# A change to a kernel

A Trainium2 kernel in raw Bass. Each change is traced through the code before it is run; then its result is given, and at the end why.

## The inputs

From the reference program:

~~~python
D_MODEL = 1024
BATCH = 1
SEQ = 256
DEPTH = 1
CHUNK = 64
HEAD_DIM = 64
N_BRANCH = 4
BRANCH_WIDTH = D_MODEL // N_BRANCH
CONV_WIDTH = 3
SC_WIDTH = BRANCH_WIDTH
SB_HEADS = BRANCH_WIDTH // HEAD_DIM
SB_WIDTH = SB_HEADS * HEAD_DIM
SB_BLOCK = 128
RW_HEADS = BRANCH_WIDTH // HEAD_DIM
RW_WIDTH = RW_HEADS * HEAD_DIM
RW_DECAY_LORA = 64
RW_A_LORA = 64
RW_GATE_LORA = 128
RW_GN_EPS = 64e-5
RW_DECAY_SCALE = math.exp(-0.5)
SG_GROUPS = 4
SG_WIDTH = BRANCH_WIDTH
SG_GROUP_WIDTH = SG_WIDTH // SG_GROUPS
SG_CHUNK = 128
D_FF = ((8 * D_MODEL // 3 + 127) // 128) * 128
RMS_EPS = 1e-6
LN_EPS = 1e-5
SC_OFF = 0
SB_OFF = SC_OFF + 3 * SC_WIDTH
RW_OFF = SB_OFF + 3 * SB_WIDTH
RW_COLS = 3 * RW_WIDTH + RW_DECAY_LORA + RW_A_LORA + RW_GATE_LORA
SG_OFF = RW_OFF + RW_COLS
GATE_OFF = SG_OFF + 2 * SG_WIDTH
IN_COLS = GATE_OFF + N_BRANCH * D_MODEL
DEPTH_2 = 2
N_A = DEPTH_2 // 2
N_B = DEPTH_2 - N_A
MIX_WIDTH = D_MODEL
MEM_LEN = 256
MEM_HEADS = 4
SWA_KV_HEADS = 4
EPS = 1e-6
def setup_inputs(seed=0):
    out = dict(first_inputs(seed))
    for name, value in second_inputs(seed + 1).items():
        if name != "x":
            out[name + "_2"] = value
    return out
def setup_inputs(seed=0):
    import zlib
    import numpy as np
    out = dict(_drawn_inputs(seed))
    spreads = {}
    factors = {'gate_b': 3.319,
     'rw_w2': 3.731,
     'rw_a0': 6.818,
     'rw_k_k': 8.0,
     'rw_k_a': 6.116,
     'rw_gn_g': 6.726,
     'rw_gn_b': 8.0,
     'sg_ln_g': 8.0,
     'sg_ln_b': 29.939,
     'sg_b': 5.686,
     'norm_mix_2': 4.231,
     'pool_scale_2': 4.195,
     'kv_norm_2': 8.0,
     'k_norm_2': 21.74,
     'q_norm_2': 22.258,
     'mem_norm_2': 8.0,
     'mem_q_norm_2': 8.0,
     'mem_k_norm_2': 8.0,
     'sinks_2': 64.0,
     'norm_mlp_2': 5.162}
    for name, (base, spread) in spreads.items():
        noise = np.random.default_rng([zlib.crc32(name.encode()), seed]).standard_normal(out[name].shape)
        drawn = base * np.exp(spread * noise) if base else spread * noise
        out[name] = jnp.asarray(drawn.astype(out[name].dtype))
    for name, factor in factors.items():
        out[name] = (out[name] * factor).astype(out[name].dtype)
    return out
~~~

## The kernel

This version passes the check below. Parts that the changes do not touch are left out, as marked.

~~~python
import math
from contextlib import ExitStack
import numpy as np
import concourse.bass as bass
from concourse import mybir
F32 = mybir.dt.float32
F32R = mybir.dt.float32r
BF16 = mybir.dt.bfloat16
ALU = mybir.AluOpType
ACT = mybir.ActivationFunctionType
AX_X = mybir.AxisListType.X
P = 128
T = 256
D = 1024
KT = D // P
BW = 256
DFF1 = ((8 * D // 3 + 127) // 128) * 128
FT1 = DFF1 // P
# ... lines 19 to 24 stand in the diff
QH, KVH = 12, 4
PG, PGW = 4, 96
LN2 = math.log(2.0)
_ORDER = [("rw", 4), ("sc", 3), ("sg", 2), ("sb", 3),
          ("gate0", 4), ("out0", 1), ("gate1", 4), ("out1", 1), ("gate2", 4), ("out2", 1),
          ("gate3", 4), ("out3", 1), ("wo", 4), ("ffn", 3 * NI1),
          ("mkv0", 2), ("in0q", 1), ("in0m", 4), ("wout0", 4), ("ffn0", 2 * NI2),
          ("mkv1", 2), ("kv", 2), ("in1", 4), ("wout1", 4), ("ffn1", 2 * NI2)]
PAN = {}
_at = 0
for _n, _c in _ORDER:
    PAN[_n] = _at
    _at += _c
NPAN = _at
NARROW = PAN["in0m"]
_PCOLS = [("mix_g", 8), ("gate_b", 32), ("sc_w", 6), ("mu", 8), ("w0", 2), ("a0", 2), ("k_k", 2),
          ("k_a", 2), ("r_k", 2), ("gn_g", 2), ("gn_b", 2), ("ln_g", 2), ("ln_b", 2), ("ffn_g", 8),
          ("conv", 6 * FT1), ("fin_g", 8), ("mix2_g", 16), ("pool_s", 6), ("kv_g", 8), ("k_g", 1),
          ("q_g", 1), ("mem_g", 16), ("mq_g", 2), ("mk_g", 2), ("mlp_g", 16), ("sinks", 12)]
PC = {}
_at = 0
for _n, _c in _PCOLS:
    PC[_n] = _at
    _at += _c
NPC = _at
_CCOLS = [("ident", 128), ("ones", 128), ("bones", 128), ("suffix", 128), ("strict", 128),
          ("incl", 128), ("dist", 384), ("count", 64), ("eps", 8)]
CC = {}
_at = 0
for _n, _c in _CCOLS:
    CC[_n] = _at
    _at += _c
NCC = _at
EPS6, EPS5, EPSG, KKB, ONE = range(5)
LEVELS = (1, 2, 4, 8, 16, 32, 64)
def shape_constants():
    c = np.zeros((P, NCC), np.float32)
    r = np.arange(P)
    def put(name, a):
        c[:, CC[name]:CC[name] + a.shape[1]] = a
    put("ident", np.eye(P))
    put("ones", np.ones((P, P)))
    put("bones", (r[:, None] // 64 == r[None, :] // 64) * 1.0)
    put("suffix", (r[:, None] >= r[None, :]) * 1.0)
    put("strict", (r[:, None] < r[None, :]) * 1.0)
    put("incl", (r[:, None] <= r[None, :]) * 1.0)
    key = np.arange(2 * P)[None, :]
    own = r[:, None] - r[None, :]
    both = r[:, None] + P - key
    put("dist", np.concatenate([np.where(own >= 0, -own, -1e32),
                                np.where((both >= 0) & (both < P), -both, -1e32)], 1))
    t = np.arange(16)
    put("count", np.tile(np.concatenate([1.0 / np.minimum(t + 1, w) for w in (2, 4, 8, 16)])[None], (P, 1)))
    e = np.zeros((P, 8))
    e[:, EPS6], e[:, EPS5], e[:, EPSG], e[:, KKB], e[:, ONE] = 1e-6, 1e-5, 64e-5, 10 * LN2, 1.0
    put("eps", e)
    lv = np.zeros((P, len(LEVELS), P), np.float32)
    for i, b in enumerate(LEVELS):
        lv[:, i] = ((r[:, None] // (2 * b) == r[None, :] // (2 * b)) & (r[:, None] % (2 * b) < b)
                    & (r[None, :] % (2 * b) >= b))
    return c, lv
def build(nc, A):
    ctx = ExitStack()
    sems = {}
    def S(name):
        if name not in sems:
            sems[name] = ctx.enter_context(nc.semaphore(name))
        return sems[name]
    base = 16512
    top = [base]
    def place(name, shape, dt=F32, at=None):
        size = int(np.prod(shape[1:])) * (2 if dt == BF16 else 4)
# ... lines 97 to 192 left out
    ht = place("ht", [P, 2, T])
    hmax = place("hmax", [P, 3, 24])
    wmax = place("wmax", [P, 3, 24])
    mat_end = top[0]
    pm0 = place("pm0", [P, 8, T], at=at16)
    ptm0 = place("ptm0", [P, 4, 2, T], at=at16 + 8 * K)
    top[0] = l0
    zp = place("zp", [PGW, 8, T + 16])
    s2 = place("s2", [PGW, 8, T + 16])
    s4 = place("s4", [PGW, 8, T + 16])
    top[0] = mat_end
    qs = place("qs", [P, 6, T])
    ks = place("ks", [P, 2, T])
    ksw = place("ksw", [P, 2, T])
    vs = place("vs", [P, 2, T])
    vsn = place("vsn", [P, 2, T])
    ss = place("ss", [P, QH, 3 * P])
    pt = place("pt", [P, 8, 3 * P], at=at16)
    pm1 = place("pm1", [P, 8, T], at=h_end["vsn"])
    ptm1 = place("ptm1", [P, 4, 2, T], at=at16)
    wk2 = place("wk2", [P, KT, T], at=h_end["zp"])
    G = [nc.alloc_psum_tensor(f"G{i}", [P, 2, T], F32) for i in range(2)]
    DB = [nc.alloc_psum_tensor(f"D{i}", [P, 2, T], F32) for i in range(4)]
    M = [nc.alloc_psum_tensor(f"M{i}", [P, 2, T], F32) for i in range(2)]
    GR = [G[0], G[1], M[0]]
    def c(name, lo=0, n=P, rows=slice(0, P)):
        return cst[rows, CC[name] + lo:CC[name] + lo + n]
    def eps(i):
        return cst[:, CC["eps"] + i:CC["eps"] + i + 1]
    def pcol(name, i=0, rows=slice(0, P)):
        return par[rows, PC[name] + i:PC[name] + i + 1]
    def four(h):
        return h.rearrange("p j (c t) -> p (j c) t", c=2)
    def flat(bank):
        return bank[:, :, :].rearrange("p a b -> p (a b)")
    class Pan:
        def __init__(self, p, it=0, step=0):
            self.p0 = p
            self.p, self.slot, self.turn = p + it * step, p % SLOTS, p // SLOTS + it * (step // SLOTS)
    def reach(eng, sem, value):
        if not (isinstance(value, int) and value <= 0):
            eng.wait_ge(S(sem), value)
    class Own:
        def __init__(self, eng, sem):
            self.eng, self.sem, self.n = eng, S(sem), 0
        def __call__(self, ins):
            ins.then_inc(self.sem, 1)
            self.n += 1
            self.eng.wait_ge(self.sem, self.n)
    WHAT = {}
    for name, n in _ORDER:
        for i in range(n):
            WHAT[PAN[name] + i] = (name, i)
    OUTS = ("out0", "out1", "out2", "out3")
    W = [("norm", 0)] + [("panel", PAN["rw"] + i) for i in range(4)]
    W += [("rw_low",), ("panel", PAN["sc"]), ("rw_gates",), ("panel", PAN["sc"] + 1), ("rw_cum",),
          ("panel", PAN["sc"] + 2), ("panel", PAN["sg"]), ("rw_key",), ("panel", PAN["sg"] + 1), ("rw_mix",),
          ("panel", PAN["sb"]), ("sg_gelu",), ("panel", PAN["sb"] + 1), ("rw_turn",), ("sc",),
          ("panel", PAN["sb"] + 2), ("sg_mean",)]
    rw = [("rw_prod", i) for i in range(4)] + [("inv_first",)]
    for l in range(1, len(LEVELS)):
        rw += [("inv_t", l), ("inv_x", l)]
    rw += [("rw_rhs", 0), ("rw_sol", 0), ("rw_state",), ("rw_rhs", 1), ("rw_sol", 1), ("rw_out",),
           ("rw_gn1",), ("rw_gn2",)]
    sbs = [[("sg_turn",)], [("sg_mix",), ("sb_turn",)]]
    for h in range(4):
        sbs += [[("sb_z", h), ("sb_e", h)], [("sb_q", h), ("sb_a", h)], [("sb_o", h)]]
    fill = []
    for b in range(4):
        fill += [("panel", PAN[f"gate{b}"] + i) for i in range(4)] + ([("panel", PAN[f"out{b}"])] if b < 3 else [])
    slots = []
    for f in fill:
# ... lines 265 to 281 stand in the diff
    W += [("panel", PAN["mkv0"]), ("root", 2), ("final_norm",), ("parts", 3)]
    W += [("panel", PAN["mkv0"] + 1), ("panel", PAN["in0q"]), ("hn", 0), ("turn_mv", 0), ("mem_norm", 1), ("root", 3),
          ("read", PAN["in0q"])]
    W += [("panel", PAN["in0m"]), ("hn", 1), ("panel", PAN["in0m"] + 1), ("score_m", 0),
          ("panel", PAN["in0m"] + 2),
          ("turn_p", 0), ("panel", PAN["in0m"] + 3), ("pv_m", 0), ("pool_mm",)]
    W += [("panel", PAN["wout0"] + i) for i in range(4)] + [("parts", 4), ("ffn", 1), ("parts", 5)]
    W += [("panel", PAN["mkv1"]), ("panel", PAN["mkv1"] + 1), ("root", 5),
          ("panel", PAN["kv"]), ("parts5b",), ("panel", PAN["kv"] + 1), ("hn", 2), ("turn_mv", 1),
          ("panel", PAN["in1"]), ("hn", 3), ("swap_k",), ("turn_v",), ("panel", PAN["in1"] + 1), ("hn", 4),
          ("panel", PAN["in1"] + 2), ("hn", 5), ("score_m", 1), ("panel", PAN["in1"] + 3), ("hn", 6), ("turn_p", 1),
          ("hn", 7), ("score_s", 0), ("exp_s", 0), ("score_s", 1), ("soft_s", 0), ("pv_m", 1), ("exp_s", 1),
          ("score_s", 2), ("soft_s", 1), ("pv_s", 0), ("pv_s", 1), ("exp_s", 2), ("pv_s", 2), ("pv_s", 3),
          ("soft_s", 2), ("pv_s", 4), ("pv_s", 5)]
    W += [("panel", PAN["wout1"] + i) for i in range(4)] + [("parts", 6), ("ffn", 2), ("store",)]
    RES = ("wo", "wout0", "wout1")
    FF = [(NI1, 2, PAN["ffn"], 1), (NI2, 1, PAN["ffn0"], 3), (NI2, 1, PAN["ffn1"], 5)]
    XLN = {"rw": 4, "wo": 8, "ffn": 12, "in0q": 16, "wout0": 20, "ffn0": 24, "kv": 28, "wout1": 32, "ffn1": 36}
    RESN = {"wo": 0, "wout0": 3, "wout1": 5}
    FRES = [1, 4, 6]
    SCALED = ("in0q", "in0m", "kv", "in1")
    gbank, gread = {}, {}
    reads = {"g_act": 0, "g_scaled": 0}
    use = 0
    for step in W:
        if step[0] == "panel":
            if WHAT[step[1]][0] in OUTS:
                use += 4
            elif WHAT[step[1]][0] not in RES:
                gbank[step[1]] = use % 2
                sem = "g_scaled" if WHAT[step[1]][0] in SCALED else "g_act"
                reads[sem] += 1
                gread[step[1]] = (sem, reads[sem])
                use += 1
    def projected(eng, name, i):
        sem, count = gread[PAN[name] + i]
        eng.wait_ge(S(sem), count)
    def walk(eng, handlers):
        for step in W:
            if step[0] in handlers:
                handlers[step[0]](*step[1:])
    def ffn_walk(eng, f, up, down, done=None):
        ni, nu, p0, _ = FF[f]
        body = 3
        up(0, [Pan(p0 + u) for u in range(nu)], 0)
        def pair(i, it, step):
            at = p0 + nu + i * (nu + 1)
            idx = i + it * body
            up(idx + 1, [Pan(at + u, it, step) for u in range(nu)], i + 1)
            down(idx, Pan(at + nu, it, step), i, False)
        pair(0, 0, 0)
        n = (ni - 3) // body
        with eng.Fori(0, n) as it:
            for u in range(body):
                pair(1 + u, it, body * (nu + 1))
        if done is not None:
            done[0] = p0 + nu + (1 + n * body) * (nu + 1) + 2
        for i in range(1 + n * body, ni - 1):
            pair(i, 0, 0)
        down(ni - 1, Pan(p0 + ni * (nu + 1) - 1), ni - 1, True)
    block = ctx.enter_context(nc.Block())
    @block.sync
    def _(sp):
        def load(pan, src, width=PT * P):
            if not (isinstance(pan.p, int) and pan.p < SLOTS):
                sp.wait_ge(S("w_lo"), pan.p - SLOTS + 1)
            sp.dma_start(raw[:, pan.slot, 0:width], src).then_inc(S(f"w_land{pan.slot}"), 16)
        def run(lo, hi, skip):
            n = (hi - lo) // SLOTS
            with sp.Fori(0, n) as it:
                for u in range(SLOTS):
                    load(Pan(lo + u, it, SLOTS), A["wall"][bass.ds(it * SLOTS + (lo + u - skip), 1), :, :]
# ... lines 354 to 370 left out
    def _(pool):
# ... lines 372 to 389 left out
        def sc():
            projected(pool, "sc", 2)
            own(tt(ucv[:, :, 2:T + 2], z_sc[:, 2:4, :], z_sc[:, 4:6, :], ALU.mult))
            for i, tap in enumerate((ycv[:, :, :], z_sc[:, 2:4, :], z_sc[:, 4:6, :])):
# ... lines 394 to 407 left out
    def _(pe):
# ... lines 409 to 416 left out
        def tile3(out, pan, q, width, hi, lo, start, stop, skip=False):
# ... lines 418 to 428 left out
        def first_panel(out, pan, count):
            order = {XLN["wout0"]: (3, 2, 1, 0), XLN["wout1"]: (3, 0, 1, 2)}.get(count, (0, 1, 2, 3))
            for at, i in enumerate(order):
# ... lines 432 to 446 left out
        def begin(p):
            panel(p, (0,))
        def panel(p, ns=(0, 1)):
            name, i = WHAT[p]
# ... lines 451 to 455 left out
            if name in OUTS:
# ... lines 457 to 675 left out
        def ffn(f):
            ni, nu, p0, r0 = FF[f]
            ring = G if nu == 2 else GR
            for b in ("G0", "G1", "M0", "D0", "D1", "D2", "D3"):
                free(b)
            def up(j, pans, js):
                for u, pan in enumerate(pans):
                    pe.wait_ge(S("w_lo"), pan.p + 1)
                    if js >= nu % 2 + 1:
                        pe.wait_ge(S(f"up_read{f}"), nu * (j - 1) + u + 1 if nu == 2 else j - 1)
                    bank = ring[u if nu == 2 else js % 3]
                    if pan.p0 == p0 and isinstance(pan.p, int) and pan.p == p0:
                        ins = first_panel(bank, pan, XLN[WHAT[p0][0]])
# ... lines 689 to 691 left out
                    if isinstance(j, int) and j == 0 and f:
                        norm_stat(2 * f + 2)
            def down(i, pan, js, last):
                pe.wait_ge(S("w_lo"), pan.p + 1)
                pe.wait_ge(S(f"hid{f}"), nu * i + nu)
                for n in range(8):
                    for q in range(2):
                        ins = tile3(DB[n // 2][:, n % 2, :], pan, 2 * n + q, P, hh[:, js % 3, q, :],
                                    hl[:, js % 3, q, :], js == 0 and n % 2 == 0 and q == 0, last and q == 1, skip=True)
# ... lines 701 to 704 left out
            n = ni * nu
# ... lines 706 to 765 left out
        def pool_mm():
# ... lines 767 to 769 left out
            for n, g in enumerate((3, 2, 1, 0)):
# ... lines 771 to 817 left out
        walk(pe, {"begin": begin, "norm": norm_stat, "root": norm_stat, "panel": panel,
# ... lines 819 to 822 left out
                  "sg_var": lambda: sg_sum(sgn, "sg_v", ("sg_sq", 1)),
# ... lines 824 to 835 left out
    def _(act):
# ... lines 837 to 854 left out
        def split(pan):
            w = PT * (PGW if isinstance(pan.p, int) and NARROW <= pan.p < NARROW + 4 else P)
            act.wait_ge(S(f"w_land{pan.slot}"), 16 * (pan.turn + 1))
            if not (isinstance(pan.p, int) and pan.p < SLOTS):
                act.wait_ge(S("pe_panel"), pan.p - SLOTS + 1)
            signal(fn(whi[:, pan.slot, 0:w], raw[:, pan.slot, 0:w], ACT.Copy), "w_hi")
        def split_to(p):
            while done[0] < min(p, NPAN):
                split(Pan(done[0]))
                done[0] += 1
# ... lines 865 to 900 left out
        def norm(n):
            squares(n)
            root(n)
            if n == 0:
                split_to(1)
# ... lines 906 to 926 left out
        def panel(p):
            split_to(p + 3)
            name, i = WHAT[p]
            if name in RES + OUTS + SCALED:
# ... lines 931 to 949 left out
            if name == "rw":
# ... lines 951 to 1011 left out
        def rw_gn1():
            act.wait_ge(S("rw_yc"), 1)
            signal(fn(ysq[:], y[:], ACT.Square), "rw_ysq")
        def rw_gn2():
            act.wait_ge(S("rw_var"), 1)
            own(ln(yr[:], DB[3][:, :, :], bias=eps(EPSG), scale=1.0 / 64))
            signal(fn(yr[:], yr[:], ACT.Exp, scale=-0.5), "rw_rs")
            act.wait_ge(S("rw_fin"), 1)
            act.wait_ge(S("pe_panel"), PAN["out1"] + 1)
            signal(fn(hh1[:, 1, :, :], y[:], ACT.Copy), "branch_h")
        def sc():
            act.wait_ge(S("sc_y"), 1)
            signal(fn(hh1[:, 0, :, :], ycv[:], ACT.Copy), "branch_h")
        def sg_gelu():
            projected(act, "sg", 1)
            signal(fn(sgt[:], z_sg[:], ACT.Square), "sg_z2")
            act.wait_ge(S("sg_z3"), 1)
            tables("exp_and_others")
            signal(fn(sgt[:], sgt[:], ACT.Tanh, scale=math.sqrt(2.0 / math.pi)), "sg_e")
        def sg_mean():
            act.wait_ge(S("sg_c"), 1)
            signal(fn(sgn[:], sgv[:], ACT.Square), "sg_sq")
        def sg_var():
            act.wait_ge(S("sg_v"), 1)
            act.wait_ge(S("nrm"), 4)
            own(ln(rstd[:], DB[3][:, 0, :], bias=eps(EPS5), scale=1.0 / BW))
            signal(fn(rstd[:], rstd[:], ACT.Exp, scale=-0.5), "sg_rs")
        def sg_turn():
            act.wait_ge(S("sg_turned"), 1)
            signal(fn(sgn[:], DB[3][:, :, :], ACT.Copy), "sg_vn")
        def sg_mix():
            act.wait_ge(S("sg_y"), 1)
            signal(fn(hh1[:, 1, :, :], z_sg[:, 0:2, :], ACT.Copy), "branch_h")
        def sb_turn():
            act.wait_ge(S("sb_turned"), 1)
            act.wait_ge(S("rw_kt"), 1)
            signal(fn(sbv[:], DB[1][:, :, :], ACT.Copy), "sb_vn")
        def sb_e(h):
            act.wait_ge(S("sb_zp"), h + 1)
            if h == 0:
                act.wait_ge(S("sg_mixed"), 1)
            else:
                act.wait_ge(S("sb_att"), h)
            signal(fn(z3[:], flat(DB[0])[:, 0:3 * P], ACT.Copy, scale=0.125), "sb_zs")
            act.wait_ge(S("sb_abs"), h + 1)
            own(fn(l3[:], l3[:], ACT.Exp))
            signal(ln(l3[:], l3[:], bias=eps(ONE)), "sb_ln")
        def sb_a(h):
            act.wait_ge(S("sb_arg"), h + 1)
            signal(fn(z3[:], z3[:], ACT.Exp), "sb_exp")
        def sb_o(h):
            j, o = h // 2, 64 * (h % 2)
            act.wait_ge(S("sb_op"), h + 1)
            ins = fn(z_sb[o:o + 64, j, :], flat(DB[0])[o:o + 64, 0:T], ACT.Copy)
            signal(ins, "sb_out")
            if h == 3:
                act.wait_ge(S("sb_out"), 4)
                act.wait_ge(S("pe_panel"), PAN["out0"] + 1)
                signal(fn(hh1[:, 0, :, :], z_sb[:, 0:2, :], ACT.Copy), "branch_h")
        def merge_split():
            act.wait_ge(S("pe_panel"), PAN["gate3"] + 4)
            for i in range(4):
                act.wait_ge(S("merged"), 8 + i + 1)
                signal(fn(xh[:, 2 * i:2 * i + 2, :], merged[:, 2 * i:2 * i + 2, :], ACT.Copy, scale=0.5),
                       "xh")
        def ffn(f):
            ni, nu, p0, _ = FF[f]
            def high_hid(j, u, js):
                act.wait_ge(S("prod"), 2 * j + u + 1)
                if u == 0 and js >= 2:
                    act.wait_ge(S("pe_panel"), p0 + 2 * nu + (j - 3) * (nu + 1) + 1)
# ... lines 1083 to 1090 stand in the diff
                            act.wait_ge(S("zeros2"), 1)
                        if js >= 1:
                            act.wait_ge(S("prod"), 2 * j + u - 1)
                        fn(upad[:, u, :, 2:T + 2], G[u][:, :, :], ACT.Copy)
                        for s_ in range(2):
                            w2 = par[:, bass.ds(2 * j + (PC["conv"] + 2 * 2 * FT1 + s_ * FT1 + u), 1)]
                            ins = fn(cv[:, u, s_, :], G[u][:, s_, :], ACT.Copy, scale=w2)
                        signal(ins, f"up_read{f}")
                        if u:
                            high_hid(j, 0, js)
                        act.wait_ge(S("conv"), 2 * j + u + 1)
                        signal(fn(sgm[:, u, :], cv[:, u, 0, :], ACT.Tanh, scale=0.5), "silu_e")
                    else:
                        if js == 0:
                            root(2 * f + 2)
                        act.wait_ge(S(f"up_read{f}"), j + 1)
                        if js >= 2:
                            act.wait_ge(S(f"hid{f}"), j - 1)
                        fn(hid[:, js % 3, :, :], rel[:, js % 3, :, :], ACT.Square)
                        if js >= 2:
                            act.wait_ge(S("pe_panel"), p0 + 2 * nu + (j - 3) * (nu + 1) + 1)
                        signal(fn(hh[:, js % 3, :, :], rel[:, js % 3, :, :], ACT.Square), f"hid_h{f}")
                if nu == 2 and js == 0:
                    high_hid(0, 1, 0)
            def down(i, pan, js, last):
                tail = isinstance(i, int) and i == ni - 2
                if not tail:
                    more(pan, 2)
                if nu == 2 and not last:
                    high_hid(i + 1, 1, js + 1)
                if tail:
                    more(pan, 2)
            def more(pan, ahead):
                q = Pan(pan.p0 + ahead)
                if isinstance(pan.p, int):
                    split_to(pan.p + ahead + 1)
                else:
                    q.p = pan.p + ahead
                    q.turn = pan.turn + (pan.p0 + ahead) // SLOTS - pan.p0 // SLOTS
                    split(q)
            if nu == 2:
                tables("exp_and_others")
            ffn_walk(act, f, up, down, done)
            tables("natural_log_exp_and_others")
        def mem_stat():
            for i in range(4):
                act.wait_ge(S("ld_mem"), 16)
                signal(fn(mwk[:, 2 * i:2 * i + 2, :], mem[:, 2 * i:2 * i + 2, :], ACT.Square), "mem_sq")
            act.wait_ge(S("mem_st"), 1)
            own(ln(mrstd[:], M[1][:, 0, :], bias=eps(EPS6), scale=1.0 / D))
            signal(fn(mrstd[:], mrstd[:], ACT.Exp, scale=-0.5), "mem_rs")
        def mem_norm(l):
            act.wait_ge(S("mem_n"), l + 1)
            high_m(l + 1, mwk)
        def hn(i):
            src, _, _, need = HEADS[i]
            projected(act, *need)
            if i:
                act.wait_ge(S("hn_ss"), i)
            signal(fn(hsq[:], src if i > 4 else src[:], ACT.Square), "hn_sq")
            act.wait_ge(S("hn_ss"), i + 1)
            if i:
                act.wait_ge(S("hn"), i)
            own(ln(hy[:], M[1][:, :, :], bias=eps(EPS6), scale=1.0 / 64))
            signal(fn(hy[:], hy[:], ACT.Exp, scale=-0.5), "hn_y")
        def turn_mv(l):
            act.wait_ge(S("mv_t"), l + 1)
            signal(fn(mvn[:], M[0][:, :, :], ACT.Copy), "mvn")
        def turn_v():
            act.wait_ge(S("vs_t"), 1)
            signal(fn(vsn[:], M[0][:, :, :], ACT.Copy), "vsn")
# ... lines 1162 to 1178 left out
        def pool_mm():
            act.wait_ge(S("pe_panel"), PAN["in0m"] + 4)
            for n, i in enumerate((2, 1, 0)):
# ... lines 1182 to 1185 left out
        def exp_s(g):
            act.wait_ge(S("ws_max"), g + 1)
            own(fn(wmax[:, 0, 8 * g:8 * g + 8], wmax[:, 0, 8 * g:8 * g + 8], ACT.Exp))
            for h in range(4 * g, 4 * g + 4):
                for b, (lo, hi) in enumerate(((0, P), (P, 3 * P))):
# ... lines 1191 to 1206 left out
        walk(act, {"norm": norm, "squares": squares, "root": root, "parts": parts, "parts5b": parts5b, "panel": panel,
# ... lines 1208 to 1210 left out
                   "sg_gelu": sg_gelu, "sg_mean": sg_mean, "sg_var": sg_var, "sg_turn": sg_turn,
# ... lines 1212 to 1216 left out
    def _(dve):
# ... lines 1218 to 1225 left out
        def split(pan):
            w = PT * (PGW if isinstance(pan.p, int) and NARROW <= pan.p < NARROW + 4 else P)
            dve.wait_ge(S("w_hi"), pan.p + 1)
            signal(tt(wlo[:, pan.slot, 0:w], raw[:, pan.slot, 0:w], f32(whi[:, pan.slot, 0:w]), SUB), "w_lo")
        def split_to(p):
            while done[0] < min(p, NPAN):
                split(Pan(done[0]))
                done[0] += 1
        def newton(y, a, n, bias, tmp, read=None):
            own(tt(tmp, y, y, MUL))
            ins = stt(tmp, a, n * bias, tmp, ADD, MUL)
            if read is None:
                own(ins)
            else:
                signal(ins, read[0])
                dve.wait_ge(S(read[0]), read[1])
            own(ts(tmp, tmp, -0.5 / n, 1.5, MUL, ADD))
            own(tt(y, y, tmp, MUL))
        def low(k, i, src):
            dve.wait_ge(S("xh"), k)
            signal(tt(xl[:, 2 * i:2 * i + 2, :], src, f32(xh[:, 2 * i:2 * i + 2, :]), SUB), "xl")
        def low_b(k, slot, src):
            dve.wait_ge(S("branch_h"), k)
            signal(tt(hl1[:, slot, :, :], src, f32(hh1[:, slot, :, :]), SUB), "branch")
        def scaled(dst, src, scale, gain, i, name, g0):
            stt(dst[:, 2 * i, :], src[:, 2 * i, :], pcol(gain, g0 + 2 * i), scale[:], MUL, MUL)
            signal(stt(dst[:, 2 * i + 1, :], src[:, 2 * i + 1, :], pcol(gain, g0 + 2 * i + 1), scale[:], MUL, MUL), name)
        def root(n):
            dve.wait_ge(S("rs"), n + 1)
            newton(rstd[:], M[1][:, 0, :], D, 1e-6, rtmp[:], ("rs_read", n + 1))
        def norm(n):
            root(n)
            a, b, _, (gain, g0) = NORMS[n]
            w = wk if n == 0 else wk2
            for i in range(4):
                scaled(w, x, rstd, gain, i, "nrm", g0)
                if n == 0 and i == 0:
                    split_to(1)
                low(b + i + 1, i, w[:, 2 * i:2 * i + 2, :])
            if n == 1:
                dve.wait_ge(S("pe_panel"), PAN["out3"] + 1)
                signal(nc.vector.memset(upad[:, :, :, 0:2], 0.0), "zeros2")
        def final_norm():
            for i in range(4):
                scaled(x, x, rstd, "fin_g", i, "x_ready", 0)
            nc.vector.memset(zp[:, :, 0:16], 0.0)
        def parts(n):
            _, b, _, (gain, g0) = NORMS[n]
            for i in range(4):
                dve.wait_ge(S("x_ready"), 4 * (n - 1) + i + 1)
                dve.wait_ge(S("xh"), b + i + 1)
                for k in (2 * i, 2 * i + 1):
                    ins = stt(xl[:, k, :], x[:, k, :], pcol(gain, g0 + k), f32(xh[:, k, :]), MUL, SUB)
                signal(ins, "xl")
        def parts5b():
            dve.wait_ge(S("mh"), 3)
            for k in range(KT):
                ins = stt(ml[:, k, :], x[:, k, :], pcol("mix2_g", 8 + k), f32(mh[:, k, :]), MUL, SUB)
            signal(ins, "ml")
        def panel(p):
            name, i = WHAT[p]
            if name not in OUTS:
                split_to(p + 3)
            if name in RES:
                dve.wait_ge(S("pe_panel"), p + 1)
                signal(tt(x[:, 2 * i:2 * i + 2, :], x[:, 2 * i:2 * i + 2, :], DB[i][:, :, :], ADD), "x_ready")
            elif name in OUTS:
                b = int(name[3])
                for i in range(4):
                    if i < 3:
                        dve.wait_ge(S("out_pair"), 3 * b + i + 1)
                    else:
                        dve.wait_ge(S("pe_panel"), p + 1)
                    prs = slice(2 * i, 2 * i + 2)
                    out = merged if b == 0 else sig
                    projected(dve, f"gate{b}", i)
                    signal(stt(out[:, prs, :], sig[:, prs, :], 1.0, G[i % 2 if OUT_EVEN[b] else 1 - i % 2][:, :, :],
                               ADD, MUL), "g_dve")
                    for k in ([i - 1] if i < 3 else [2, 3]) if b else []:
                        if k >= 0:
# ... lines 1306 to 1312 stand in the diff
                projected(dve, name, i)
                prs = slice(2 * i, 2 * i + 2)
                own(tt(zs[:, prs, :], z_rw[:, prs, 0:T], z_rw[:, prs, 1:T + 1], SUB))
                stt(zs[:, 2 * i, :], zs[:, 2 * i, :], pcol("mu", 2 * i), z_rw[:, 2 * i, 1:T + 1], MUL, ADD)
                signal(stt(zs[:, 2 * i + 1, :], zs[:, 2 * i + 1, :], pcol("mu", 2 * i + 1),
                           z_rw[:, 2 * i + 1, 1:T + 1], MUL, ADD), "rw_shift")
        def read(p):
            name, i = WHAT[p]
            dve.wait_ge(S("pe_panel"), p + 1)
            rows = slice(0, PGW if name == "in0m" else P)
            if name == "in0q" or (name == "in1" and i == 0):
                dst = mq[:, :, :]
            elif name == "in0m":
                dst = zp[:, 6 - 2 * i:8 - 2 * i, 16:16 + T]
            elif name == "kv":
                dst = (ks, vs)[i][:, :, :]
            else:
                dst = qs[:, 2 * i - 2:2 * i, :]
            signal(tt(dst, G[gbank[p]][rows, :, :], rstd[rows, :].unsqueeze(1).broadcast_to([rows.stop, 2, T]), MUL),
                   "g_scaled")
            if name == "in0m":
                projected(dve, name, i)
                pool(3 - i)
        use, OUT_EVEN = 0, {}
        for step in W:
            if step[0] == "panel":
                nm = WHAT[step[1]][0]
                if nm in OUTS:
                    OUT_EVEN[int(nm[3])] = use % 2 == 0
                    use += 4
                elif nm not in RES:
                    use += 1
        def rw_low():
            dve.wait_ge(S("rw_e"), 1)
            signal(ts(e2[:, 1, :], e2[:, 1, :], 0.5, 0.5, MUL, ADD), "rw_e2")
        def rw_gates():
            dve.wait_ge(S("rw_low_read"), 1)
            own(ts(ew[:], ew[:], 0.5, 0.5, MUL, ADD))
        def rw_cum():
            for jc in range(4):
                j, ch = divmod(jc, 2)
                ins = nc.vector.tensor_tensor_scan(cum[:, jc, 1:P + 1], c("ones"), ew[:, j, ch * P:(ch + 1) * P],
                                                   0.0, MUL, ADD)
            own(ins)
            own(nc.vector.tensor_copy(mid[:], cum[:, :, 64:65]))
            own(tt(cum[:], cum[:], mid[:].broadcast_to([P, 4, P + 1]), SUB))
            signal(tt(esc[:], cum[:, 0:4:2, P:P + 1].rearrange("p a b -> p (a b)"),
                      mid[:, 1:4:2, :].rearrange("p a b -> p (a b)"), ADD), "rw_cum")
        def rw_key():
            for j in range(2):
                ins = ts(kk[:, j, :], zs[:, 2 + j, :], pcol("k_k", j), None, MUL)
            own(ins)
            signal(tt(bon[:], kk[:], kk[:], MUL), "rw_ksq")
            for j in range(2):
                ins = ts(kp[:, j, :], ew[:, 2 + j, :], 1.0, pcol("k_a", j), SUB, MUL)
            own(ins)
            own(stt(kp[:], kp[:], 1.0, zs[:, 2:4, :], ADD, MUL))
            dve.wait_ge(S("rw_kss"), 1)
            signal(ts(bon[:], DB[3][:, :, :], 1e-24, None, MAX), "rw_kmax")
            dve.wait_ge(S("rw_krs"), 1)
            newton(e2[:], bon[:], 1, 0.0, vn[:])
            own(stt(kk[:], kk[:], -1.0, e2[:], MUL, MUL))
            own(stt(ew[:, 2:4, :], kk[:], -1.0, ew[:, 2:4, :], MUL, MUL))
        def rw_mix():
            dve.wait_ge(S("rw_dec"), 1)
            tt(ar[:, :, 0, :], four(kk), em[:, :, 0:P], MUL)
            tt(ar[:, :, 1, :], four(zs[:, 0:2, :]), em[:, :, 1:P + 1], MUL)
            tt(bt[:], four(ew[:, 2:4, :]), ei[:], MUL)
            tt(kt[:], four(kp), ei[:], MUL)
            for j in range(2):
                ins = stt(bon[:, j, :], zs[:, j, :], pcol("r_k", j), kp[:, j, :], MUL, MUL)
# ... lines 1384 to 1430 left out
            dve.wait_ge(S("ld_sgw"), 16)
            signal(tt(sgw[:], sgw[:], c("incl").unsqueeze(1).broadcast_to([P, 4, P]), MUL), "sg_tril")
            dve.wait_ge(S("sg_z2"), 1)
            own(ts(sgt[:], sgt[:], 0.044715, 1.0, MUL, ADD))
            signal(tt(sgt[:], sgt[:], z_sg[:], MUL), "sg_z3")
            dve.wait_ge(S("sg_e"), 1)
            own(ts(sgt[:], sgt[:], 0.5, 0.5, MUL, ADD))
            signal(tt(z_sg[:], z_sg[:], sgt[:], MUL), "sg_gelu")
        def sg_mean():
            dve.wait_ge(S("sg_s"), 1)
            dve.wait_ge(S("sg_gelu"), 1)
            for j in range(2):
                ins = stt(sgv[:, j, :], DB[3][:, 0, :], -1.0 / BW, z_sg[:, 2 + j, :], MUL, ADD)
            signal(ins, "sg_c")
        def sg_var():
            dve.wait_ge(S("sg_rs"), 1)
            newton(rstd[:], DB[3][:, 0, :], BW, 1e-5, rtmp[:])
            for j in range(2):
                ins = stt(sgv[:, j, :], sgv[:, j, :], pcol("ln_g", j), rstd[:], MUL, MUL)
            own(ins)
            for j in range(2):
                ins = ts(sgv[:, j, :], sgv[:, j, :], pcol("ln_b", j), None, ADD)
            signal(ins, "sg_norm")
        def sg_mix():
            dve.wait_ge(S("sg_mixed"), 1)
            signal(tt(z_sg[:, 0:2, :], z_sg[:, 0:2, :], DB[3][:, :, :], MUL), "sg_y")
            low_b(2, 1, z_sg[:, 0:2, :])
        strict = c("strict").unsqueeze(1).broadcast_to([P, 2, P])
        def diag(h):
            return h[:].rearrange("p (a t) -> p a t", a=3)[:, 0:3:2, :]
        def sb_e(h):
            dve.wait_ge(S("sb_zs"), h + 1)
            reach(dve, "sb_op", h)
            signal(stt(l3[:], z3[:], -1.0, z3[:], MUL, MIN), "sb_abs")
            dve.wait_ge(S("sb_ln"), h + 1)
            own(stt(l3[:], z3[:], 0.0, l3[:], MAX, ADD))
            signal(tt(diag(l3), diag(l3), strict, MUL), "sb_sp")
        def sb_a(h):
            dve.wait_ge(S("sb_qp"), h + 1)
            own(tt(z3[:], z3[:], flat(DB[1])[:, 0:3 * P], SUB))
            signal(ts(z3[:], z3[:], 0.0, None, MIN), "sb_arg")
            dve.wait_ge(S("sb_exp"), h + 1)
            nc.vector.tensor_copy(l3[:, P:2 * P], z3[:, P:2 * P])
            signal(tt(diag(l3), diag(z3), strict, MUL), "sb_att")
        def sb_o(h):
            if h == 3:
                low_b(3, 0, z_sb[:, 0:2, :])
        def merge_split():
            for i in range(4):
                dve.wait_ge(S("merged"), 8 + i + 1)
                dve.wait_ge(S("xh"), 4 + i + 1)
                prs = slice(2 * i, 2 * i + 2)
                signal(stt(xl[:, prs, :], merged[:, prs, :], 0.5, f32(xh[:, prs, :]), MUL, SUB), "xl")
        def ffn(f):
            ni, nu, p0, _ = FF[f]
            class Step:
                def __init__(self, item, n):
                    self.item, self.n, self.k = item, n, 0
                def __call__(self, ins):
                    ins.then_inc(S(f"ffn_own{f}"), 1)
                    self.k += 1
                    dve.wait_ge(S(f"ffn_own{f}"), self.item * self.n + self.k)
            def more(pan, ahead):
                if isinstance(pan.p, int):
                    split_to(pan.p + ahead + 1)
                else:
                    q = Pan(pan.p0 + ahead)
                    q.p = pan.p + ahead
                    split(q)
            def low_hid(j, u, js):
                dve.wait_ge(S(f"hid_h{f}"), 2 * j + u + 1)
# ... lines 1502 to 1509 stand in the diff
                        dve.wait_ge(S(f"up_read{f}"), t + 1)
                        for i, sh in ((1, 1), (0, 0)):
                            for s_ in range(2):
                                w = par[:, bass.ds(2 * j + (PC["conv"] + i * 2 * FT1 + s_ * FT1 + u), 1)]
                                ins = stt(cv[:, u, s_, :], upad[:, u, s_, sh:sh + T], w, cv[:, u, s_, :], MUL, ADD)
                            if i:
                                step(ins)
                            else:
                                signal(ins, "conv")
                        if u:
                            low_hid(j, 0, js)
                        dve.wait_ge(S("silu_e"), t + 1)
                        step(stt(sgm[:, u, :], sgm[:, u, :], 1.0, cv[:, u, 0, :], ADD, MUL))
                        signal(stt(hid[:, js % 3, u, :], sgm[:, u, :], 0.5, cv[:, u, 1, :], MUL, MUL), "prod")
                    else:
                        if js == 0:
                            root(2 * f + 2)
                        dve.wait_ge(S("pe_panel"), pan.p + 1)
                        signal(stt(rel[:, js % 3, :, :], GR[js % 3][:, :, :], 0.0,
                                   rstd[:].unsqueeze(1).broadcast_to([P, 2, T]), MAX, MUL), f"up_read{f}")
                        dve.wait_ge(S(f"hid_h{f}"), j + 1)
                        signal(tt(hl[:, js % 3, :, :], hid[:, js % 3, :, :], f32(hh[:, js % 3, :, :]), SUB), f"hid{f}")
                if nu == 2 and js == 0:
                    low_hid(0, 1, 0)
            def down(i, pan, js, last):
                tail = isinstance(i, int) and i == ni - 2
                if not tail:
                    more(pan, 2)
                if nu == 2 and not last:
                    low_hid(i + 1, 1, js + 1)
                if tail:
                    more(pan, 2)
            ffn_walk(dve, f, up, down, done)
            dve.wait_ge(S("pe_panel"), p0 + ni * (nu + 1))
            for i in range(4):
                signal(tt(x[:, 2 * i:2 * i + 2, :], x[:, 2 * i:2 * i + 2, :], DB[i][:, :, :], ADD), "x_ready")
        def mem_stat():
            dve.wait_ge(S("mem_rs"), 1)
            newton(mrstd[:], M[1][:, 0, :], D, 1e-6, rtmp[:], ("mem_rs_read", 1))
        def mem_norm(l):
            if l:
                dve.wait_ge(S("ml"), 1)
            for k in range(KT):
                ins = stt(mwk[:, k, :], mem[:, k, :], pcol("mem_g", 8 * l + k), mrstd[:], MUL, MUL)
            signal(ins, "mem_n")
            dve.wait_ge(S("mh"), l + 1)
            signal(tt(ml[:], mwk[:], f32(mh[:]), SUB), "ml")
        def hn(i):
            src, gain, g0, _ = HEADS[i]
            src = src if i > 4 else src[:]
            gain = pcol(gain, g0) if gain else gq8[:, g0:g0 + 1]
            dve.wait_ge(S("hn_y"), i + 1)
            newton(hy[:], M[1][:, :, :], 64, 1e-6, ht[:], ("hn_read", i + 1))
            signal(stt(src, src, gain, hy[:], MUL, MUL), "hn")
        def swap_k():
            dve.wait_ge(S("hn"), 4)
            nc.vector.tensor_copy(ksw[0:64, :, :], ks[64:128, :, :])
            signal(nc.vector.tensor_copy(ksw[64:128, :, :], ks[0:64, :, :]), "ksw")
        def score_m(l):
            pm = (pm0, pm1)[l]
            for h in range(4):
                a = slice(2 * h, 2 * h + 2)
                dve.wait_ge(S("sm"), 4 * l + h + 1)
                own(nc.vector.tensor_reduce(hmax[:, 0, a], DB[h][:, :, :], AX_X, MAX))
                signal(ts(hmax[:, 1, a], hmax[:, 0, a], -1.0, None, MUL), "sm_max")
            for h in range(4):
                a = slice(2 * h, 2 * h + 2)
                dve.wait_ge(S("sm_exp"), 8 * l + 2 * h + 2)
                own(nc.vector.reciprocal(hmax[:, 0, a], hmax[:, 2, a]))
                for t_ in range(2):
                    b = 2 * h + t_
# ... lines 1581 to 1599 left out
        def pool_mm():
            for n, i in enumerate((2, 1, 0)):
# ... lines 1602 to 1623 left out
        def soft_s(g):
# ... lines 1625 to 1628 left out
            for h in range(4 * g, 4 * g + 4):
                for b, (lo, hi) in enumerate(((0, P), (P, 3 * P))):
# ... lines 1631 to 1643 left out
        walk(dve, {"read": read, "norm": norm, "root": root, "final_norm": final_norm, "parts": parts, "parts5b": parts5b,
                   "panel": panel, "rw_low": rw_low, "rw_gates": rw_gates, "rw_cum": rw_cum, "rw_key": rw_key,
                   "rw_mix": rw_mix, "rw_turn": rw_turn, "rw_prod": rw_prod, "inv_first": inv_first,
                   "inv_x": inv_x, "rw_state": rw_state, "rw_gn1": rw_gn1, "rw_gn2": rw_gn2, "sc": sc,
                   "sg_gelu": sg_gelu, "sg_mean": sg_mean, "sg_var": sg_var, "sg_mix": sg_mix, "sb_e": sb_e,
# ... lines 1649 to 1652 left out
def kernel(**a):
# ... lines 1654 to 1669 left out
    def interleave(up, down, nu):
        n = down.shape[0]
        up = up.reshape(n, nu, *up.shape[1:])
# ... lines 1673 to 1686 left out
    parts.append(panels(tiles(a["w_o"][0])))
    order = [t + s * FT1 for t in range(FT1) for s in range(2)]
    parts.append(interleave(panels(tiles(a["w_up"][0], order)), pairs(a["w_down"][0]), 2))
# ... lines 1690 to 1734 left out
~~~

## The check

Each version is built for the chip and then run in the instruction-level simulator with its race detector on. The run must end, and the outputs must be finite and agree with the reference within bounds. A version can fail by a data race, a semaphore race, a deadlock, NaN or inf, wrong values, a read of memory that it has not written, or a refusal by the build. The simulator fills memory that was never written with NaN and refuses most reads of bytes that still belong to an earlier tile.

## Change 1, to the kernel above

~~~diff
--- before.py
+++ after.py
@@ -19,6 +19,7 @@
 DFF2 = 4 * D
 NI1 = FT1 // 2
 NI2 = DFF2 // P // 2
+RW_ENDS = 3
 PT = 16
 SLOTS = 3
 DECAY = math.exp(-0.5)
@@ -265,17 +266,18 @@
         if WHAT[f[1]][0] not in OUTS:
             slots.append(("begin", f[1]))
         slots.append(f)
-    last = len(slots) - 6
-    after = 0
+    held = [i for i in range(len(slots)) if i + 1 < len(slots) and WHAT[slots[i + 1][1]][0] in OUTS]
+    put = {i: [] for i in range(len(slots))}
+    put[0].append(("sg_var",))
+    for i, f in enumerate(slots):
+        if f[0] == "panel" and i not in held and sbs:
+            put[i] += sbs.pop(0)
+    room = [i for i in range(3, len(slots)) if i not in held][:-RW_ENDS]
+    for k, step in enumerate(rw):
+        put[room[k * len(room) // len(rw)]].append(step)
     for i, f in enumerate(slots):
         W.append(f)
-        if i == 0:
-            W.append(("sg_var",))
-        if f[0] == "panel" and after < len(sbs):
-            W += sbs[after]
-            after += 1
-        if i >= 2:
-            W += rw[min(i - 2, last) * len(rw) // last:min(i - 1, last) * len(rw) // last]
+        W += put[i]
     W += [("panel", PAN["out3"]), ("merge_split",)]
     W += [("mem_load",), ("panel", PAN["wo"]), ("panel", PAN["wo"] + 1), ("mem_stat",)]
     W += [("panel", PAN["wo"] + 2), ("panel", PAN["wo"] + 3), ("norm", 1), ("mem_norm", 0), ("ffn", 0), ("squares", 2)]
@@ -1083,8 +1085,7 @@
                 signal(fn(hh[:, js % 3, u, :], hid[:, js % 3, u, :], ACT.Copy), f"hid_h{f}")
             def up(j, pans, js):
                 for u, pan in enumerate(pans):
-                    if not (nu == 2 and u and isinstance(j, int) and j == ni - 1):
-                        more(pan, 2)
+                    more(pan, 2)
                     act.wait_ge(S("pe_panel"), pan.p + 1)
                     if nu == 2:
                         if js == 0 and u == 0:
@@ -1306,7 +1307,8 @@
                             dve.wait_ge(S("g_dve"), 4 * b + k + 1)
                             prs = slice(2 * k, 2 * k + 2)
                             signal(tt(merged[:, prs, :], merged[:, prs, :], sig[:, prs, :], ADD), "merged")
-                split_to(p + 3)
+                if b < 3:
+                    split_to(p + 3)
             elif name in SCALED and name != "in0q":
                 read(p)
             elif name == "rw":
@@ -1502,8 +1504,7 @@
                 signal(tt(hl[:, js % 3, u, :], hid[:, js % 3, u, :], f32(hh[:, js % 3, u, :]), SUB), f"hid{f}")
             def up(j, pans, js):
                 for u, pan in enumerate(pans):
-                    if not (nu == 2 and u and isinstance(j, int) and j == ni - 1):
-                        more(pan, 2)
+                    more(pan, 2)
                     if nu == 2:
                         t = 2 * j + u
                         step = Step(t, 2)
~~~

### Trace

**Step 1. The diff, hunk by hunk.**
- Hunk 1 adds `RW_ENDS = 3`, a plain number.
- Hunk 2 rebuilds the part of `W` that spreads `sbs` and `rw` over `slots`. It changes the issue order on PE, ACT and DVE. Touched indirectly, among others: PSUM DB[0], DB[1], DB[3], buffers `hh1`, `hl1`, `z_sb`, and semaphores `branch_h`, `branch`, `sb_*`, `rw_*`.
- Hunk 3 (ACT `ffn.up`) makes `more(pan, 2)` unconditional. It touches `whi` slots, `w_hi`, and waits on `w_land*` and `pe_panel`.
- Hunk 4 (DVE `panel`, OUTS branch) does `split_to(p + 3)` only for `b < 3`. It touches `wlo` and `w_lo`.
- Hunk 5 (DVE `ffn.up`) matches hunk 3, on `wlo` and `w_lo`.

**Step 2. The slot indices.** `fill` holds four gate panels for each b, and an out panel for b = 0, 1, 2. Each gate panel becomes `("begin", p)` then the panel; an out panel stands alone.
- b=0: begins at 0, 2, 4, 6; panels at 1, 3, 5, 7; out0 at 8.
- b=1: panels at 10, 12, 14, 16; out1 at 17.
- b=2: panels at 19, 21, 23, 25; out2 at 26.
- b=3: panels at 28, 30, 32, 34.

So `len(slots)` is 35. `held` picks each i whose successor is an out panel: 7, 16, 25. `slots[i + 1][1]` is a panel number for both kinds of entry, so the lookup is legal.

**Step 3. Where `sbs` goes.** `sbs` has 2 + 4·3 = 14 lists: `sg_turn`; `sg_mix, sb_turn`; then three per head. Panels not held are 1, 3, 5, 8, 10, 12, 14, 17, 19, 21, 23, 26, 28, 30, 32, 34, sixteen places, so no list is lost. By hand:
- 1: `sg_turn`; 3: `sg_mix, sb_turn`.
- head 0: 5, 8, 10. Head 1: 12, 14, 17. Head 2: 19, 21, 23.
- head 3: `sb_z, sb_e` at 26, `sb_q, sb_a` at 28, `sb_o` at 30.

The old loop used every panel, held ones included: 1, 3, 5, 7, 8, 10, 12, 14, 16, 17, 19, 21, 23, 25. There `("sb_o", 3)` came at 25, directly before out2 at 26. Now it comes four slots after out2. `W.append(f)` precedes `W += put[i]`, so even `("sb_z", 3)` at 26 follows the out2 panel.

**Step 4. Where `rw` goes.** `rw` has 4 + 1 + 12 + 8 = 25 steps. `room` is 3..34 without 7, 16, 25, which is 29 entries; without the last three it is 26, ending at 31. For k=0 the place is 3; for k=12, 12·26//25 = 12, so room[12] = 17; for k=24, 24·26//25 = 24, so room[24] = 30. `rw_gn2` is thus at 30, after `("sb_o", 3)` in the same `put[30]`. The order of branch 3 before branch 4 survives, and all rw steps precede out3. The internal order of `rw` holds, since the index never decreases.

**Step 5. Does out2 consume what head 3 produces?** The branch buffers have two slots:
- ACT `sc` writes `hh1[:, 0]`, `branch_h` 1.
- ACT `sg_mix` writes `hh1[:, 1]`, `branch_h` 2; DVE follows with `low_b(2, 1, ...)`.
- ACT `sb_o(3)` waits `act.wait_ge(S("pe_panel"), PAN["out0"] + 1)` and writes `hh1[:, 0]`; DVE does `low_b(3, 0, z_sb[:, 0:2, :])`.
- ACT `rw_gn2` waits `PAN["out1"] + 1` and writes `hh1[:, 1]`.

The wait for out0 before slot 0 is overwritten says that out0 reads the sc data. The wait for out1 before slot 1 is overwritten says that out1 reads the sg data. That leaves sb and rw for out2 and out3. In the old order at slot 26 the rw steps issued were `rw[0:21]`, so `rw_out` (index 22) and both `rw_gn` steps were still to come. Out2 could not have been rw there. Out2 reads slot 0 with the sb branch, out3 the rw branch.

**Step 6. What does PE do at out2 now?** The PE body under `if name in OUTS:` is left out, so its exact wait line is not visible. `signal(..., "branch")` in `low_b` is the increment that publishes `hl1`, and its third one publishes the operands of out2. In the passing order PE needed that third increment before streaming out2's moving operands, since engines are ordered only by semaphores, as the Trainium skill's architecture page states. A wait for `branch` ≥ 3 at or before out2's matmuls is therefore the natural form.

Follow it with numbers. PE has issued slots 0 to 25; `branch` is 2, from sc and sg. PE reaches out2 and needs 3. The third increment is DVE's `low_b(3, ...)`, which waits `S("branch_h") >= 3`. That is ACT's copy in `sb_o(3)`, after `act.wait_ge(S("sb_out"), 4)`, and the fourth `sb_out` follows `act.wait_ge(S("sb_op"), 4)`. `sb_op` 4 signals PE's own product for head 3, which PE's walk reaches at slot 30.

**Step 7. Can another engine break that circle?** ACT, at slot 26, needs `sb_zp` 4 in `sb_e(3)`, again a PE step after out2. DVE at out2 waits `out_pair` or `S("pe_panel") >= p + 1` from the same PE panel. Neither can supply `sb_op` 4. PE's instruction stream is its own program order, and a wait standing in it holds what follows. The circle is PE out2 → DVE `low_b(3)` → ACT `sb_o(3)` → PE `sb_o(3)`, which lies behind out2. It closes on every schedule.

**Step 8. Is out1 in the same trouble?** It needs `branch` 2. `sg_mix` sits at 3, and `sg_var` at 0, so this is far ahead of 17. For out0, `sc` lies before the whole region. Only out2 is overtaken.

**Step 9. Hunk 4.** At out3, `split_to(p + 3)` is skipped, and DVE next runs `merge_split`, then the first `wo` panel. That panel begins with `if name not in OUTS: split_to(p + 3)`, ahead of its `pe_panel` wait. PE's first `wo` weights were already covered by the call at gate3's last panel, which reaches p + 2. Nothing is starved.

**Step 10. Hunks 3 and 5, last trip.** `DFF1` = 2816, FT1 = 22, NI1 = 11. The loop covers pairs 1..6, then 7, 8, 9; `up(10)` runs in pair 9 with panels at, at+1. For u=1, `more` splits through panel at+3, whose slot was panel at's. ACT waits `pe_panel >= at + 1`, which it already met for u=0. DVE waits for `w_hi`, which ACT issues first in its own u=1 trip. `split_to` in the tail then has less left to do. These waits are satisfiable.

**Step 11. Weighing.** The FFN hunks and the out3 hunk close. Moving head 3 behind out2 does not: out2 needs the branch operand whose producer PE itself issues later. The uncertainty is the unseen OUTS lines on PE; were the wait absent there, a stale read of slot 0 would show as a race or wrong values. The forecast is that PE stops at out2 and the run hangs.

Verdict before the run: it deadlocks (chance of passing: 3 in 100).

### Result

The version deadlocked.

~~~text
DeadlockException: Deadlock detected!
simulate(): machine quiescent with 5 timeline(s) still parked — deadlock:
  Core 0: DVE waits for PE, PE waits for DVE.
  The program has branches, so an instruction said to be still to come may never run.
  Core 0: DVE is stuck at I-8657 (EventSemaphore, just before kernel.py:1303): out_pair (Sem149) is 6 and must be >= 7. PE I-1972 (Matmult, kernel.py:424) would add 1, but comes 12 instructions after I-1960, where PE is stuck; 5 more instructions would add to it.
  Core 0: PE is stuck at I-1960 (EventSemaphore, just before kernel.py:422): branch (Sem118) is 2 and must be >= 3. DVE I-8699 (TensorTensor, kernel.py:1250) would add 1, but comes 24 instructions after I-8657, where DVE is stuck; 1 more instruction would add to it.
  Core 0: PL is stuck at I-296 (EventSemaphore, just before kernel.py:390): branch (Sem118) is 2 and must be >= 4. DVE I-8699 (TensorTensor, kernel.py:1250) would add 1, but comes 24 instructions after I-8657, where DVE is stuck; 1 more instruction would add to it.
  Core 0: SP is stuck at I-10021 (FusedRegOps, just before kernel.py:350): w_lo (Sem107) is 28 and must be >= 29. DVE I-8677 (TensorTensor, kernel.py:1230) would add 1, but comes 12 instructions after I-8657, where DVE is stuck; 82 more instructions would add to it.
  Core 0: ACT is stuck at I-7145 (EventSemaphore, just before kernel.py:1057): sb_zp (Sem148) is 3 and must be >= 4. PE I-2014 (Matmult, kernel.py:663) would add 1, but comes 50 instructions after I-1960, where PE is stuck.
~~~

## Trying a fix

Steps 3, 6 and 7 already found this. PE is stuck with `branch` 2 of 3, and ACT with `sb_zp` 3 of 4, since `("sb_z", 3)` stands at slot 26 behind out2. The `i not in held` test on `sbs` leaves only eleven places before slot 26 for fourteen lists. A repair must put `("sb_o", 3)` before out2. Readmitting slots 7, 16 and 25 gives exactly fourteen and keeps `rw` off them.

~~~diff
--- before.py
+++ after.py
@@ -271,5 +271,5 @@
     put[0].append(("sg_var",))
     for i, f in enumerate(slots):
-        if f[0] == "panel" and i not in held and sbs:
+        if f[0] == "panel" and sbs:
             put[i] += sbs.pop(0)
     room = [i for i in range(3, len(slots)) if i not in held][:-RW_ENDS]
~~~

Head 3 now lands at 21, 23 and 25, so the third `branch` increment no longer depends on PE work behind out2. The `rw` spread, `RW_ENDS` and the other hunks stay. The new risk is the mixed order: `inv_first` moves behind `("sb_o", 0)`, and `rw_state` at 24 now precedes `("sb_o", 3)`. A bank or wait in left-out PE lines could object, but both chains keep their own order, so a pass is likely. Chance of passing: 85 in 100.

The patched version passed the check.

The run confirms that the fourteen `sbs` lists end soon enough for out2. The patched version was not run on a chip. This cures the fault by order alone, with no wait added or loosened. It gives up part of the change: the fourteen `sbs` lists stand at exactly their old slots, so slots 7, 16 and 25 carry sb work again, while `rw` keeps its new spread. The unheld begin slots before slot 26 would be another place to try for those lists; no run shown tests that. The out3 and FFN hunks ran only together with it, so neither is proven alone.

## Why change 1 failed

The rule: a wait in an engine's in-order stream cannot be met by an increment issued behind it, nor by another engine's increment that depends on something issued behind it. The message shows this; the code gives the order. DVE itself is parked at the out2 panel, ahead of its own `low_b(3, 0, z_sb[:, 0:2, :])`. Before the change, `("sb_o", 3)` stood at slot 25, ahead of out2 on every engine that walks `W`.

A chip would hang too (not run): the Trainium skill's page on debugging hangs lists unsatisfiable semaphore waits as a cause.

The trace in hindsight. The forecast was right. Step 3 decided it; steps 6 and 7 closed the circle.

One figure is off. Step 5 says "at slot 26 the rw steps issued were `rw[0:21]`": before out2 the last bound is 24·25//29 = 20, so `rw[0:20]`; 21 holds only after slot 26's own steps. `rw_out`, index 22, is still to come either way.

Step 6 inferred PE's wait from left-out lines; the result confirms it. Step 7's circle through ACT exists, but the message names a shorter one, between PE and DVE. The failing run stopped before out3 and the FFN, so it left steps 9 and 10 untested; the patched version keeps those lines and passed with them.

To carry over. When a change redistributes steps over a shared issue order, find the new slot of the last producer of each panel's operands and check that it still comes before that panel on every engine that walks the order.
